# A change to a kernel

A Trainium2 kernel in raw Bass. Each change is traced through the code before it is run; then its result is given, and at the end why.

## The inputs

From the reference program:

~~~python
D_MODEL = 1024
BATCH = 1
SEQ = 256
DEPTH = 1
PLE_DIM = 256
EPS = 1e-6
GLA_HEADS = 4
GLA_DK = D_MODEL // 2 // GLA_HEADS
GLA_DV = D_MODEL // GLA_HEADS
GLA_RANK = 16
GLA_TAU = 16.0
GLA_CHUNK = 64
GLA_QK_W = GLA_HEADS * GLA_DK
GLA_V_W = GLA_HEADS * GLA_DV
ATT_GROUPS = ((128, 1), (512, 4), (2048, 16))
ATT_HEADS_PER_GROUP = 4
ATT_HEAD_DIM = 128
N_ATT_GROUPS = len(ATT_GROUPS)
N_ATT_HEADS = N_ATT_GROUPS * ATT_HEADS_PER_GROUP
ATT_W = ATT_HEADS_PER_GROUP * ATT_HEAD_DIM
ATT_BLOCK = 128
REL_BUCKETS = 32
REL_MAX_DIST = 2048
D_FF = 4 * D_MODEL
NEG_INF = -1e30
SPLIT_SIZES = (GLA_QK_W, GLA_QK_W, GLA_V_W, GLA_V_W, GLA_RANK,
               N_ATT_GROUPS * 3 * ATT_W, 2 * D_MODEL)
IN_COLS = sum(SPLIT_SIZES)
DEPTH_2 = 2
CHUNK = 64
N_MIXERS = 2
N_CONV_LAYERS = (DEPTH_2 + 1) // 2
N_MLA_LAYERS = DEPTH_2 // 2
D_FF_2 = 2816
FFN_RES_WEIGHT = 0.5
CONV_WIDTH = 31
N_HEADS = 8
QK_NOPE = 128
QK_ROPE = 64
V_HEAD = 128
Q_LORA = 512
KV_LORA = 256
Q_BLOCK = 128
def setup_inputs(seed=0):
    out = dict(first_inputs(seed))
    for name, value in second_inputs(seed + 1).items():
        if name != "x":
            out[name + "_2"] = value
    return out
def setup_inputs(seed=0):
    import zlib
    import numpy as np
    out = dict(_drawn_inputs(seed))
    spreads = {}
    factors = {'ln1': 3.483,
     'b_a': 3.555,
     'gla_gn': 7.559,
     'ln2': 3.054,
     'ln3': 54.508,
     'ffn_norm1_2': 5.117,
     'mix_norm_2': 4.343,
     'ffn_norm2_2': 5.973,
     'conv_norm_2': 4.15,
     'mla_q_norm_2': 8.0,
     'mla_kv_norm_2': 8.0,
     'final_norm_2': 8.084}
    for name, (base, spread) in spreads.items():
        noise = np.random.default_rng([zlib.crc32(name.encode()), seed]).standard_normal(out[name].shape)
        drawn = base * np.exp(spread * noise) if base else spread * noise
        out[name] = __import__('jax').numpy.asarray(drawn.astype(out[name].dtype))
    for name, factor in factors.items():
        out[name] = (out[name] * factor).astype(out[name].dtype)
    return out
~~~

## The kernel

This version passes the check below. Parts that the changes do not touch are left out, as marked.

~~~python
from contextlib import ExitStack
import numpy as np
import concourse.bass as bass
from concourse import mybir
F32 = mybir.dt.float32
F32R = mybir.dt.float32r
I32 = mybir.dt.int32
ACT = mybir.ActivationFunctionType
ALU = mybir.AluOpType
AX_X = mybir.AxisListType.X
P = 128
D = 1024
T = 256
NT = T // P
NC = D // P
EPS = 1e-6
# ... lines 17 to 23 stand in the diff
ATT_GROUPS = ((128, 1), (512, 4), (2048, 16))
ATT_G, ATT_H, HD = 3, 4, 128
# ... lines 26 to 29 left out
CONV_W = 31
MLA_H, NOPE, ROPE, VH, Q_LORA, KV_LORA = 8, 128, 64, 128, 512, 256
# ... lines 32 to 40 left out
GAIN_AT, _n = {}, 0
for _name, _c in GAINS:
    GAIN_AT[_name] = _n
# ... lines 44 to 73 left out
    def __init__(self, name, src, groups, kns, moving, evac, layout="F", width=W, loop=None):
        self.name, self.src, self.groups, self.kns = name, src, groups, kns
        self.moving, self.evac, self.layout, self.width, self.loop = moving, evac, layout, width, loop
# ... lines 77 to 81 left out
        first, per, turns = self.loop
# ... lines 83 to 85 left out
    def block(self, g, j):
        return self.block0 + g * len(self.kns) + j
def program(nc, a, out):
    with ExitStack() as ctx:
        def sb(name, shape, dt=F32):
            return ctx.enter_context(nc.sbuf_tensor(name, shape, dt))
        def sem(name):
            return ctx.enter_context(nc.semaphore(name))
        guard = nc.sbuf_tensor("plain", [P, 64, T], F32)
        plain = guard.__enter__()
        guard.__exit__(None, None, None)
        parts = sb("parts", [P, 32, 2, T], F32R)
# ... lines 98 to 102 left out
        val = sb("val", [P, 2, T])
        t1 = sb("t1", [P, 2, T])
        work = sb("work", [P, 5, T])
        t2, gated = work[:, 0:2, :], work[:, 2:4, :]
# ... lines 107 to 109 left out
        rstd = sb("rstd", [P, T])
# ... lines 111 to 113 left out
        ident = sb("ident", [P, P])
        ones = sb("ones", [P, P])
        tri = sb("tri", [P, P])
        flip = sb("flip", [P, P])
        gain = sb("gain", [P, GAIN_N])
        taps = sb("taps", [P, NC, CONV_W])
# ... lines 120 to 122 left out
        consts = sb("consts", [P, 2])
        blast = sb("blast", [P, 16])
        sbias = sb("sbias", [P, 2, ATT_G, T])
        logit = sb("logit", [P, 9 * P])
# ... lines 127 to 133 stand in the diff
        onehot = probT[0:REL_BUCKETS + 1, :]
        posi = t1[:, 1, :].bitcast(I32)
        bias_dram = nc.dram_tensor("bias_rows", (ATT_G, ATT_H, BIAS_N), F32, kind="Internal").ap()
# ... lines 137 to 142 stand in the diff
            return plain[:, u:u + n, :].rearrange("p a b -> p (a b)")
        def bcast(ap, n):
# ... lines 145 to 148 left out
        def cols(ap, at=0, width=W):
            v = rows(ap)
            return lambda g, k, n: [(0, width, v[:, k:k + n, bass.ds(g * width + at, width)])]
# ... lines 152 to 162 left out
        K8 = [4, 4]
        K22 = [3, 3, 3, 3, 3, 3, 2, 2]
        K32 = [4] * 8
        def from_xa(k):
            return xa[:, k, :, :]
        def from_parts(c):
            return lambda k: parts[:, c + k, :, :]
        phases = []
        def add(*args, **kw):
            phases.append(Phase(*args, **kw))
        add("ha", wide(w_in, COL_HA, P), 1, K8, from_xa, ("ha",), width=P)
        add("gla_q", cols(w_in, 0), 2, K8, from_xa, ("keep", 0))
# ... lines 175 to 190 stand in the diff
        def ffn(w, i, nxt):
            add(f"{w}_up{i}", pair_cols(a[f"{w}_w1_2"][i], a[f"{w}_w3_2"][i]), 2 * FF2 // W, K8, from_xa,
# ... lines 193 to 196 left out
        pw1 = a["conv_w_pw1_2"][0]
# ... lines 198 to 214 left out
        by = {p.name: p for p in phases}
# ... lines 216 to 235 left out
        after = {"w_out": "mlp1", "mlp2": "w_pg", "pw2": "ffn2_up0", "ffn1_down0": "pw1", "ffn2_down0": "ffn1_up1",
                 "ffn1_down1": "mla_a", "w_o": "ffn2_up1"}
        norms, pairs, sums = {}, {}, 0
# ... lines 239 to 244 left out
        pair_of = {"w_out": "mlp1", "mlp2": "w_pg", "w_pp": "ln_f", "ffn1_down0": "pw1", "pw2": "ffn2_up0",
                   "ffn2_down0": "ffn1_up1", "ffn1_down1": "mla_a", "w_o": "ffn2_up1", "ffn2_down1": "final"}
        norm_at = {"gla_q": "w_in", "mlp1": "mlp1", "w_pg": "w_pg", "ffn1_up0": "ffn1_up0", "pw1": "pw1",
# ... lines 248 to 253 stand in the diff
        s_p = sem("s_p")
        s_rel = sem("s_rel")
# ... lines 256 to 266 left out
        new_x = sem("new_x")
# ... lines 268 to 272 left out
        kept = sem("kept")
# ... lines 274 to 277 left out
        s_pe = sem("s_pe")
        s_dv = sem("s_dv")
        s_ac = sem("s_ac")
        order = {"pe": {}, "dv": {}, "ac": {}}
# ... lines 282 to 302 stand in the diff
            e.wait_ge(s_dv, order["dv"][n])
        def ac_did(e, n):
            e.wait_ge(s_ac, order["ac"][n])
        def locate(s):
            return blocks[s]
        block = ctx.enter_context(nc.Block())
        @block.sync
        def _(sp):
            at = 0
            for name, n in GAINS:
                v = a[name]
                v = v if len(v.shape) == 1 else v.rearrange("a n -> (a n)")
                sp.dma_start(gain_rows[at:at + n, :], v.rearrange("(c p) -> c p", p=P)).then_inc(s_rows, 16)
# ... lines 316 to 356 left out
        def _(pe):
# ... lines 358 to 401 left out
            def transpose_to(dst, src, n=P):
                return nc.tensor.transpose(dst, src, ident[0:n, 0:n])
# ... lines 404 to 426 left out
            def gla_step(k):
# ... lines 428 to 468 left out
                if k == 4:
# ... lines 470 to 483 left out
                    last.then_inc(s_pe, 1)
                if k == 5:
                    dv_did(pe, "osq")
                    for h in range(GLA_H):
                        for vh in range(2):
# ... lines 489 to 548 stand in the diff
                        with pe.Fori(0, turns) as i:
                            for g in groups:
                                product_group(p, g, i, len(groups), False)
                        continue
                    for g in groups:
                        product_group(p, g, None, 0, g == 0)
                        if g == 0 and p.name in norm_at:
# ... lines 556 to 566 stand in the diff
                                for t in range(NT):
                                    last = transpose_to(misc[:, 0, k * T + t * P:k * T + (t + 1) * P],
                                                        plain[:, 40 + t, k * P:(k + 1) * P])
# ... lines 570 to 579 stand in the diff
                    norm_sum_step("ckv", token=True)
                if p.name == "ukv_v":
                    pe.wait_ge(kept, by["ukv_v"].kept0 + 4)
                    for n in range(2):
                        for c in range(2):
                            last = mm(misc[:, n, c * T:(c + 1) * T], ropec[:, 1:1 + P], plain[:, 28 + 2 * n + c, :],
# ... lines 586 to 594 stand in the diff
                for t in range(NT):
                    n = k * NT + t
                    last = transpose_to(misc_flat[:, t * D + k * P:t * D + (k + 1) * P],
                                        plain[:, 8 + k, t * P:(t + 1) * P])
            last.then_inc(s_pe, 1)
        @block.scalar
        def _(act):
            act_fn = nc.scalar.activation
            mine = [0]
            def step(ins):
                mine[0] += 1
                ins.then_inc(actq, 1)
                act.wait_ge(actq, mine[0])
            sides = [0]
            def settle():
                sides[0] += 1
                act.wait_ge(s_ac, sides[0])
            def round_block(p, g, j, s0, i):
                slot, kn = s0 % RING, p.kns[j]
                act.wait_ge(raw_landed[s0 % RAW], lin(landed[s0], 16 * RING // RAW, i))
                if s0 >= RING:
                    act.wait_ge(used, lin(s0 - RING + 1, RING, i))
# ... lines 617 to 628 stand in the diff
                nch = p.width // P
                act.wait_ge(used, lin(p.block(g, len(p.kns) - 1) + 1, RING if i is not None else 0, i))
                if G >= 2:
                    act.wait_ge(val_done, lin(G - 1, per, i))
                nc.scalar.copy(lohalf[:, G % 2, 0:nch, :], ps[:, G % 2, 0:nch, T:2 * T]).then_inc(lohalf_done, 1)
            def square_pair(name, c, src):
                q = pairs[name][0] + c
                act.wait_ge(new_x, q + 1)
                if q >= 2:
                    act.wait_ge(summed, q - 1)
                act_fn(sq[:, q % 2, :, :], src, ACT.Square).then_inc(squared, 1)
# ... lines 640 to 665 left out
            def gla_step(k):
# ... lines 667 to 671 left out
                if k == 1:
                    dv_did(act, "b")
                    act_fn(flat(40, 4), flat(36, 4), ACT.Exp)
                    act_fn(flat(44, 4), flat(36, 4), ACT.Exp, scale=-1.0).then_inc(s_ac, 1)
# ... lines 676 to 678 left out
                    act_fn(flat(48, 4), flat(48, 4), ACT.Exp).then_inc(s_ac, 1)
                    settle()
                if k == 2:
                    pe_did(act, "koutT")
                    dv_did(act, "gla_in")
                    nc.scalar.copy(flat(40, 4), misc_flat[:, 1024:2048]).then_inc(s_ac, 1)
                    settle()
                if k == 4:
                    pe_did(act, "o")
                    nc.scalar.copy(flat(24, 8), misc_flat[:, :]).then_inc(s_ac, 1)
# ... lines 689 to 709 stand in the diff
                square_pair("w_in", c, x[:, 2 * c:2 * c + 2, :])
            dv_did(act, "trig")
            act_fn(sin[:, :], root[:, :], ACT.Sin, scale=0.5)
            act_fn(cos[:, :], rstd[:, :], ACT.Sin, scale=-0.5, bias=consts[:, 1:2]).then_inc(s_ac, 1)
            settle()
            for p in phases:
                for groups, turns in p.segments():
# ... lines 717 to 723 left out
                    for g in groups:
                        for j in range(len(p.kns)):
# ... lines 726 to 738 stand in the diff
                    for c in range(4):
                        square_pair("ffn1_up0", c, x[:, 2 * c:2 * c + 2, :])
                if p.name == "pw1":
# ... lines 742 to 745 left out
                    act_fn(units(10, 8), units(10, 8), ACT.Silu).then_inc(s_ac, 1)
                    settle()
                if p.name == "mla_kr":
# ... lines 749 to 756 stand in the diff
            vec = nc.vector
            TT, TS, STT = vec.tensor_tensor, vec.tensor_scalar, vec.scalar_tensor_tensor
            mine = [0]
            loop = [None, 0]
            def step(ins):
                mine[0] += 1
                ins.then_inc(dve, 1)
                v.wait_ge(dve, lin(mine[0], loop[1], loop[0]))
            def done(name, ins):
                ins.then_inc(s_dv, 1)
                v.wait_ge(s_dv, order["dv"][name])
            def keep(p, g, ins):
                ins.then_inc(kept, 1)
                v.wait_ge(kept, p.kept0 + g + 1)
            def rest_block(p, g, j, s0, i):
                slot, kn = s0 % RING, p.kns[j]
                v.wait_ge(hi_done, lin(s0 + 1, RING, i))
# ... lines 774 to 785 stand in the diff
                    ins = TS(dst[:, c, 0, :], src[:, c, :], gain[:, at + c:at + c + 1], None, ALU.mult)
# ... lines 787 to 790 left out
            def split(dst, src, n):
                step(vec.tensor_copy(dst[:, :, 0, :], src))
                TT(dst[:, :, 1, :], src, dst[:, :, 0, :].bitcast(F32), ALU.subtract).then_inc(ready, n)
            def norm_step(name, dst=rstd, token=False):
# ... lines 795 to 797 left out
                vec.reciprocal(dst[:, :], root[:, :]).then_inc(norm_read, 1)
# ... lines 799 to 805 left out
            def evacuate(p, g, i, per):
# ... lines 807 to 816 left out
                if kind == "keep_sq":
                    name, c = ("cq" if g < 2 else "ckv"), g % 2
                    TT(units(2 * g, 2), val[:, :, :], r2, ALU.mult).then_inc(new_x, 1)
                    v.wait_ge(new_x, pairs[name][0] + c + 1)
                if kind == "keep_tok":
                    for t in range(NT):
                        ins = TS(plain[:, p.evac[1] + 2 * g + t, :], val[:, t, :], rstd_tok[:, t:t + 1], None, ALU.mult)
                    keep(p, g, ins)
                if kind == "func":
# ... lines 826 to 828 left out
                    TT(t1[:, :, :], val[:, :, :], r2, ALU.mult).then_inc(gate_in, 1)
                    v.wait_ge(gate_in, n + 1)
                if kind in ("swiglu", "glu") and g % 2 == 0:
                    n = p.gate0 + g // 2
                    v.wait_ge(gate_out, lin(n, per // 2, i))
                    TT(t1[:, :, :], val[:, :, :], r2, ALU.mult).then_inc(gate_in, 1)
# ... lines 835 to 851 stand in the diff
                    u = p.evac[1] + 2 * g
                    step(TT(units(u, 2), val[:, :, :], units(u, 2), ALU.mult))
                if kind == "mix":
# ... lines 855 to 863 stand in the diff
                        split_gained(xa[:, 2 * g:2 * g + 2, :, :], xs, p.evac[2] + 2 * g, 2)
                if kind == "ple":
                    v.wait_ge(gate_out, by["w_pg"].gate0 + 4)
                    xs = x[:, 2 * g:2 * g + 2, :]
# ... lines 868 to 874 stand in the diff
                    pe_did(v, "z")
# ... lines 876 to 897 left out
                if k == 3:
# ... lines 899 to 901 left out
                    for n in (1, 2):
                        pe_did(v, f"upd{n}")
                        for h in range(GLA_H):
                            at = (n % 2) * 1024 + h * GLA_DV
                            ins = STT(plain[:, 52 + n * 4 + h, :], plain[:, 48 + n * 4 + h, :],
# ... lines 907 to 909 left out
                if k == 4:
                    ac_did(v, "o")
                    done("osq", TT(flat(32, 8), flat(24, 8), flat(24, 8), ALU.mult))
# ... lines 913 to 920 stand in the diff
                        at = GAIN_AT["gla_gn"] + c
# ... lines 922 to 939 stand in the diff
            pe_did(v, "tapsT")
            done("taps", vec.tensor_copy(taps[:, :, :], ps[:, 0, 1, 0:256].rearrange("p (c j) -> p c j", c=NC)
                                         [:, :, 0:CONV_W]))
# ... lines 943 to 946 left out
            for c in range(4):
                pe_did(v, f"xT{c}")
                vec.tensor_copy(x[:, 2 * c:2 * c + 2, :], misc[:, c, :].rearrange("p (k t) -> p k t", k=2)
                                ).then_inc(new_x, 1)
                v.wait_ge(new_x, c + 1)
                split_gained(xa[:, 2 * c:2 * c + 2, :, :], x[:, 2 * c:2 * c + 2, :], GAIN_AT["ln1"] + 2 * c, 2)
# ... lines 953 to 959 stand in the diff
            step(vec.tensor_copy(ang, posi))
# ... lines 961 to 970 left out
            step(TS(cos[:, :], ang, -2.0, 1.0, ALU.mult, ALU.add))
# ... lines 972 to 986 stand in the diff
                                for j in range(len(p.kns)):
# ... lines 988 to 993 left out
                    for g in groups:
# ... lines 995 to 998 left out
                        if p.name == "w_pg" and g == 2:
                            pe_did(v, "pT")
# ... lines 1001 to 1014 stand in the diff
                    for c in range(4):
                        xs = x[:, 2 * c:2 * c + 2, :]
                        step(TT(t2[:, :, :], xs, bcast(rstd[:, :], 2), ALU.mult))
                        at = GAIN_AT["ln_f"] + 2 * c
                        TS(x[:, 2 * c, :], t2[:, 0, :], gain[:, at:at + 1], None, ALU.mult)
                        TS(x[:, 2 * c + 1, :], t2[:, 1, :], gain[:, at + 1:at + 2], None, ALU.mult
                           ).then_inc(new_x, 1)
                        v.wait_ge(new_x, pairs["ffn1_up0"][0] + c + 1)
# ... lines 1023 to 1040 stand in the diff
                        at = GAIN_AT["conv_norm_2"] + c
                        ins = STT(plain[:, 10 + c, :], plain[:, 10 + c, :], gain[:, at:at + 1], rstd[:, :],
# ... lines 1043 to 1049 left out
                    done("cqn", vec.tensor_copy(stat[:, 6:7], consts[:, 0:1]))
                    norm_step("ckv", rstd2, token=True)
                    split_gained(parts[:, 8:10, :, :], units(4, 2), GAIN_AT["mla_kv_norm_2"], 2)
                    done("ckvn", vec.tensor_copy(stat[:, 6:7], consts[:, 0:1]))
                if p.name == "ukv_v":
                    for n in range(2):
# ... lines 1056 to 1060 left out
                        ins = TT(q, q, t1[:, :, :], ALU.add)
# ... lines 1062 to 1065 left out
                    step(TT(t1[:, 0, :], misc[:, 2, 0:T], sin[:, :], ALU.mult))
                    step(TT(plain[:, 6, :], plain[:, 6, :], cos[:, :], ALU.mult))
# ... lines 1068 to 1075 stand in the diff
                at = GAIN_AT["final_norm_2"] + c
                ins = STT(plain[:, 8 + c, :], x[:, c, :], gain[:, at:at + 1], rstd[:, :], ALU.mult, ALU.mult)
# ... lines 1078 to 1081 left out
        def _(pl):
            gp = nc.gpsimd
            mine = [0]
            def step(ins):
                mine[0] += 1
                ins.then_inc(pool, 1)
                pl.wait_ge(pool, mine[0])
# ... lines 1089 to 1158 left out
~~~

## The check

Each version is built for the chip and then run in the instruction-level simulator with its race detector on. The run must end, and the outputs must be finite and agree with the reference within bounds. A version can fail by a data race, a semaphore race, a deadlock, NaN or inf, wrong values, a read of memory that it has not written, or a refusal by the build. The simulator fills memory that was never written with NaN and refuses most reads of bytes that still belong to an earlier tile. The race detector takes semaphore waits and drains, with what follows from them, as order. Queue order serves between TensorE's matmuls and transposes, except in the row-tile case below; on another engine it does not order a compute instruction's write after an earlier compute instruction's read, whatever the distance. It also counts as data races, when nothing orders them, two engines on one PSUM bank and 32-partition quadrant, reads included; two matmuls from different row tiles of one tiling mode into one bank and quadrant; and two Pool instructions in which different Q7 cores both read or both write the same 16 partitions, the cores being counted from each operand's start partition. A wait on an engine's compute instruction covers its earlier compute instructions. Most reads of SBUF or PSUM bytes last written under another tensor's name are refused, padding included.

## Change 1, to the kernel above

~~~diff
--- before.py
+++ after.py
@@ -17,7 +17,8 @@
 W = 256
 RAW = 4
 RING = 8
-AHEAD = 5
+ROUND_AHEAD = 7
+REST_AHEAD = 5
 PLE = 256
 GLA_H, GLA_DK, GLA_DV, GLA_RANK, GLA_CHUNK = 4, 128, 256, 16, 64
 GLA_QK, GLA_V = GLA_H * GLA_DK, GLA_H * GLA_DV
@@ -127,7 +128,7 @@
         probT = work[:, :, :].rearrange("p a b -> p (a b)")[:, 0:9 * P]
         wa2 = sbias[0:GLA_RANK + 1, 1, 0:2, :].rearrange("p a b -> p (a b)")
         ha = sbias[0:32, 1, 2, :]
-        stat = sb("stat", [P, 8])
+        stat = sb("stat", [P, 16])
         gain_rows = logit[0:GAIN_N, 0:P]
         dw_rows = logit[0:CONV_W, P:P + D]
         relrow = t1[0:REL_BUCKETS + 1, 0, 0:ATT_G * ATT_H]
@@ -137,6 +138,12 @@
         ps = ctx.enter_context(nc.psum_tensor("ps", [P, 2, 2, 512], F32))
         misc = ctx.enter_context(nc.psum_tensor("misc", [P, 4, 512], F32))
         misc_flat = misc[:, :, :].rearrange("p a b -> p (a b)")
+        def diag(c, j):
+            n = (c - 5) * CONV_W + j
+            if n < 9:
+                return logit[:, n * P:(n + 1) * P]
+            n -= 9
+            return plain[:, 18 + n // 2, (n % 2) * P:(n % 2 + 1) * P]
         def units(u, n=1):
             return plain[:, u:u + n, :]
         def flat(u, n=1):
@@ -175,16 +182,17 @@
         add("gla_k", cols(w_in, GLA_QK), 2, K8, from_xa, ("keep", 4))
         add("gla_v", cols(w_in, 2 * GLA_QK), 4, K8, from_xa, ("keep_tok", 8), layout="T")
         add("hr", cols(w_in, 2 * GLA_QK + GLA_V), 4, K8, from_xa, ("func", ACT.Silu, 16))
-        for g in range(ATT_G):
+        for g in (2, 0, 1):
             at, u = COL_ATT + g * 3 * ATT_W, 24 + 12 * g
             add(f"att_q{g}", cols(w_in, at), 2, K8, from_xa, ("keep", u, float(HD) ** -0.5))
             add(f"att_k{g}", cols(w_in, at + ATT_W), 2, K8, from_xa, ("keep", u + 4))
             add(f"att_v{g}", cols(w_in, at + 2 * ATT_W), 2, K8, from_xa, ("keep_tok", u + 8), layout="T")
         add("gates", cols(w_in, COL_GATE), 8, K8, from_xa, ("func", ACT.Sigmoid, 0))
-        add("y_gla", cols(a["w_o_gla"][0]), 4, K8, from_parts(12), ("times", 0))
-        add("y_att", cols(a["w_o_attn"][0]), 4, [4], from_parts(20), ("mix", 0, 8, 24))
-        add("w_out", cols(a["w_out"][0]), 4, K8, from_parts(24), ("resid", 1.0, GAIN_AT["ln2"]))
-        add("mlp1", cols(a["w_mlp1"][0]), 16, K8, from_xa, ("relu2",), loop=(1, 4, 3))
+        add("y_gla", cols(a["w_o_gla"][0]), 4, K8, lambda k: parts[:, (12 if k < 4 else 14) + k, :, :], ("times", 0))
+        add("y_att", cols(a["w_o_attn"][0]), 4, [4], from_parts(24), ("mix", 0, 8))
+        add("w_out", cols(a["w_out"][0]), 4, K8, lambda k: parts[:, (8 if k < 4 else 24) + k, :, :],
+            ("resid", 1.0, GAIN_AT["ln2"]))
+        add("mlp1", cols(a["w_mlp1"][0]), 16, K8, from_xa, ("relu2",), loop=(4, 4, 2))
         add("mlp2", cols(a["w_mlp2"][0]), 4, K32, from_parts(0), ("resid", 1.0, GAIN_AT["ln3"]))
         add("w_pg", cols(a["w_pg"][0]), 4, K8, from_xa, ("func", ACT.Sigmoid, 0))
         add("w_pp", cols(a["w_pp"][0]), 4, [2], from_parts(16), ("ple", 0))
@@ -248,6 +256,19 @@
                    "ffn2_up0": "ffn2_up0", "ffn1_up1": "ffn1_up1", "mla_a": "mla_a", "ffn2_up1": "ffn2_up1",
                    "ha": "w_in"}
         del norm_at["gla_q"]
+        upad = flat(0, 9)[:, 0:NC * (T + CONV_W - 1)].rearrange("p (c t) -> p c t", c=NC)
+        def softmax_places(ng, par):
+            n, at = ng * P, par * 3 * P
+            return (logit[:, at:at + n], logit[:, at + n:at + 3 * n], probT[:, at:at + n],
+                    probT[:, at + n:at + 3 * n], stat[:, 8 * par:8 * par + 6])
+        def logit_banks(ng, par):
+            if ng == 1:
+                return misc[:, par, 0:P], misc[:, par, P:3 * P]
+            return misc[:, 0, 0:ng * P], misc_flat[:, 512:512 + 2 * ng * P]
+        def probT_banks(ng, par):
+            if ng == 1:
+                return misc[:, 2 + par, 0:P], misc[:, 2 + par, P:3 * P]
+            return logit_banks(ng, par)
         s_rows = sem("s_rows")
         s_setup = sem("s_setup")
         s_x = sem("s_x")
@@ -282,21 +303,29 @@
         def name_steps(engine, names):
             for n in names:
                 order[engine][n] = len(order[engine]) + 1
-        heads = [f"att{h}" for h in range(ATT_H)]
-        mheads = [f"mla{h}" for h in range(MLA_H)]
+        def one_ahead(first, others):
+            names = [f"mla0.{first}"]
+            for h in range(MLA_H):
+                names += [f"mla{h + 1}.{first}"] if h + 1 < MLA_H else []
+                names += [f"mla{h}.{s}" for s in others]
+            return names
         name_steps("pe", ["gainT", "tapsT", "rel"] + [f"xT{c}" for c in range(4)]
-                   + ["z", "cum", "scores", "koutT", "upd0", "upd1", "upd2", "o", "osum"]
-                   + [f"{h}.{s}" for h in heads for s in ("qk", "pT", "pv")]
-                   + ["pT"] + ["rope_q0", "rope_q1", "rope_k"]
-                   + [f"{h}.{s}" for h in mheads for s in ("qk", "pT", "pv")] + ["outT"])
+                   + ["z", "cum", "scores", "koutT", "upd0", "upd1", "upd2", "o", "osum", "att0.qk"]
+                   + [n for h in range(3) for n in (f"att{h}.pT", f"att{h}.pv", f"att{h + 1}.qk")]
+                   + ["att3.pT", "att3.pv", "pT", "conv5", "conv6", "conv7", "rope_q0", "rope_q1", "rope_k"]
+                   + one_ahead("qk", ("pT", "pv")) + ["outT"])
+        mla_dv = ["mla0.max"]
+        for h in range(MLA_H):
+            mla_dv += [f"mla{h + 1}.max"] if h + 1 < MLA_H else []
+            mla_dv += [f"mla{h}.norm"] + ([f"mla{h - 1}.o"] if h else [])
         name_steps("dv", ["gain", "taps", "rel", "trig", "setup", "z", "abs", "log", "b", "blast", "gla_in", "attn"]
                    + ["st0", "st1", "st2", "osq", "og"]
-                   + [f"{h}.{s}" for h in heads for s in ("max", "norm", "o")]
-                   + ["ple_free", "lnf", "conv", "convn", "cqn", "ckvn", "rope_q", "rope_k"]
-                   + [f"{h}.{s}" for h in mheads for s in ("max", "norm", "o")] + ["final", "out"])
+                   + [f"att{h}.{s}" for h in range(ATT_H) for s in ("max", "norm", "o")]
+                   + ["ple_free", "lnf", "glu", "conv", "convn", "cqn", "ckvn", "rope_q", "rope_k"]
+                   + mla_dv + ["mla7.o", "final", "out"])
         name_steps("ac", ["trig", "log", "expb", "expd", "ktok", "o", "oroot"]
-                   + [f"{h}.{s}" for h in heads for s in ("exp", "pT")]
-                   + ["conv"] + [f"{h}.{s}" for h in mheads for s in ("exp", "pT")])
+                   + [f"att{h}.{s}" for h in range(ATT_H) for s in ("exp", "pT")]
+                   + ["diag5", "diag6", "diag7", "conv"] + one_ahead("exp", ("pT",)))
         def pe_did(e, n):
             e.wait_ge(s_pe, order["pe"][n])
         def dv_did(e, n):
@@ -489,60 +518,61 @@
                             last = mm(misc_flat[:, h * T:(h + 1) * T], ones[:, :], plain[:, 32 + 2 * h + vh, :],
                                       start=(vh == 0), stop=(vh == 1), skip_group_check=True)
                     last.then_inc(s_pe, 1)
-            def attend(name, step, ng, qk, value, bias):
+            def attend(name, step, ng, qk, value, bias, masked=0, par=0):
+                l0, l1, p0, p1, _ = softmax_places(ng, par)
                 if step == "qk":
+                    o0, o1 = logit_banks(ng, par)
                     for g in range(ng):
-                        for t, o in ((0, misc[:, 0, g * P:(g + 1) * P]),
-                                     (1, misc[:, 1 + g // 2, (g % 2) * T:(g % 2) * T + T])):
+                        for t, o in ((0, o0[:, g * P:(g + 1) * P]), (1, o1[:, g * T:(g + 1) * T])):
                             terms = qk(g)
                             for n, (q, k) in enumerate(terms):
                                 mm(o, q[:, t * P:(t + 1) * P], k[:, 0:(t + 1) * P], start=(n == 0), stop=False,
                                    skip_group_check=True)
-                            last = mm(o, flip[:, :], bias[:, g, (1 - t) * P:T], start=False, stop=True,
+                            m = masked * t
+                            last = mm(o[:, m:], flip[:, :], bias[:, g, (1 - t) * P + m:T], start=False, stop=True,
                                       skip_group_check=True)
                     last.then_inc(s_pe, 1)
                 if step == "pT":
                     dv_did(pe, f"{name}.norm")
-                    for n in range(3 * ng):
-                        o = misc[:, 0, n * P:(n + 1) * P] if n < ng else misc_flat[:, 512 + (n - ng) * P:
-                                                                                   512 + (n - ng + 1) * P]
-                        last = transpose_to(o, logit[:, n * P:(n + 1) * P])
+                    o0, o1 = probT_banks(ng, par)
+                    for o, l, tiles in ((o0, l0, ng), (o1, l1, 2 * ng)):
+                        for n in range(tiles):
+                            last = transpose_to(o[:, n * P:(n + 1) * P], l[:, n * P:(n + 1) * P])
                     last.then_inc(s_pe, 1)
                 if step == "pv":
                     ac_did(pe, f"{name}.pT")
-                    o = misc[:, 3, 0:T]
+                    o = misc[:, 3, 0:T] if ng > 1 else ps[:, 0, par, 0:T]
                     for g in range(ng):
-                        mm(o[:, 0:P], value(g, 0), probT[:, g * P:(g + 1) * P], start=(g == 0), stop=False,
+                        mm(o[:, 0:P], value(g, 0), p0[:, g * P:(g + 1) * P], start=(g == 0), stop=False,
                            skip_group_check=True)
                     for g in range(ng):
                         for t in range(NT):
-                            n = ng + 2 * g + t
-                            last = mm(o[:, P:T], value(g, t), probT[:, n * P:(n + 1) * P],
+                            n = 2 * g + t
+                            last = mm(o[:, P:T], value(g, t), p1[:, n * P:(n + 1) * P],
                                       start=False, stop=(g == ng - 1 and t == 1), skip_group_check=True)
                     last.then_inc(s_pe, 1)
             def att_head(h, step):
                 if step == "qk":
                     pe.wait_ge(s_bias[h % 2], 16 * (h // 2 + 1))
                     if h == 0:
-                        pe.wait_ge(kept, by["att_v2"].kept0 + 2)
+                        pe.wait_ge(kept, by["att_v1"].kept0 + 2)
                         dv_did(pe, "og")
-                    else:
-                        dv_did(pe, f"att{h - 1}.o")
+                if step == "pv" and h:
+                    dv_did(pe, f"att{h - 1}.o")
                 attend(f"att{h}", step, ATT_G, lambda g: [(plain[:, 24 + 12 * g + h, :], plain[:, 28 + 12 * g + h, :])],
                        lambda g, t: plain[:, 32 + 12 * g + 2 * (h // 2) + t, (h % 2) * P:(h % 2) * P + P],
                        sbias[:, h % 2, :, :])
             def mla_head(h, step):
-                if step == "qk":
-                    if h == 0:
-                        dv_did(pe, "rope_k")
-                    else:
-                        dv_did(pe, f"mla{h - 1}.o")
+                if step == "qk" and h == 0:
+                    dv_did(pe, "rope_k")
+                if step == "pv" and h >= 2:
+                    dv_did(pe, f"mla{h - 2}.o")
                 r = (h % 2) * ROPE
                 attend(f"mla{h}", step, 1,
                        lambda g: [(plain[:, 20 + h, :], plain[:, 32 + h, :]),
                                   (plain[r:r + ROPE, 28 + h // 2, :], plain[r:r + ROPE, 6, :])],
                        lambda g, t: plain[:, 40 + 2 * (h // 2) + t, (h % 2) * P:(h % 2) * P + P],
-                       sbias[:, 0, 0:1, :])
+                       sbias[:, 0, 0:1, :], P, h % 2)
             for p in phases:
                 for groups, turns in p.segments():
                     if turns is not None:
@@ -556,11 +586,10 @@
                             norm_sum_step(norm_at[p.name], token=p.name == "ha")
                         if p.name == "hr":
                             gla_step(g)
-                        if p.name == "gates" and g % 2 == 0:
-                            att_head(g // 2, "qk")
-                        if p.name == "gates" and g % 2 == 1:
-                            att_head(g // 2, "pT")
-                            att_head(g // 2, "pv")
+                        if (p.name == "gates" and g % 2 == 0 and g) or (p.name == "y_gla" and g == 0):
+                            att_head(g // 2 - 1 if g else 3, "pv")
+                        if p.name == "gates":
+                            att_head(g // 2, "pT" if g % 2 else "qk")
                         if p.name == "w_pg" and g == 2:
                             pe.wait_ge(s_p, 16)
                             for k in range(2):
@@ -570,10 +599,18 @@
                             last.then_inc(s_pe, 1)
                 if p.name == "hr":
                     gla_step(4)
+                if p.name == "att_q2":
                     gla_step(5)
                 if p.name == "w_pp":
                     norm_sum_step("ln_f")
                 if p.name == "pw1":
+                    dv_did(pe, "glu")
+                    for c in range(5, NC):
+                        ac_did(pe, f"diag{c}")
+                        for j in range(CONV_W):
+                            last = mm(misc[:, c - 5, 0:T], diag(c, j), upad[:, c, j:j + T],
+                                      start=(j == 0), stop=(j == CONV_W - 1), skip_group_check=True)
+                        last.then_inc(s_pe, 1)
                     norm_sum_step("conv")
                 if p.name == "mla_kr":
                     norm_sum_step("cq")
@@ -586,9 +623,12 @@
                                       start=(c == 0), stop=(c == 1), skip_group_check=True)
                         last.then_inc(s_pe, 1)
                     mm(misc[:, 2, 0:T], ropec[:, 1:1 + P], plain[:, 6, :], start=True, stop=True).then_inc(s_pe, 1)
+                    mla_head(0, "qk")
                     for h in range(MLA_H):
-                        for step in ("qk", "pT", "pv"):
-                            mla_head(h, step)
+                        if h + 1 < MLA_H:
+                            mla_head(h + 1, "qk")
+                        mla_head(h, "pT")
+                        mla_head(h, "pv")
             norm_sum_step("final")
             dv_did(pe, "final")
             for k in range(NC):
@@ -617,12 +657,12 @@
                 nc.scalar.copy(wsplit[:, slot, 0:kn, 0, 0:p.width], raw[:, s0 % RAW, 0:kn, 0:p.width]
                                ).then_inc(hi_done, 1)
             def ahead(p, g, j, i):
-                s = p.block(g, j) + AHEAD
+                s = p.block(g, j) + ROUND_AHEAD
                 if i is None:
                     if s < len(blocks):
                         round_block(*locate(s), s, None)
                 else:
-                    o = g * len(p.kns) + j + AHEAD
+                    o = g * len(p.kns) + j + ROUND_AHEAD
                     round_block(p, o // len(p.kns), o % len(p.kns), s, i)
             def take_lohalf(p, g, i, per):
                 G = p.group0 + g
@@ -689,21 +729,24 @@
                     settle()
                 if k == 5:
                     pe_did(act, "osum")
-                    act_fn(flat(48, 4), misc_flat[:, 0:1024], ACT.Sqrt, bias=consts[:, 0:1], scale=1.0 / GLA_DV
+                    act_fn(flat(44, 4), misc_flat[:, 0:1024], ACT.Sqrt, bias=consts[:, 0:1], scale=1.0 / GLA_DV
                            ).then_inc(s_ac, 1)
                     settle()
-            def attend(name, ng):
-                n0 = ng * P
-                dv_did(act, f"{name}.max")
-                act_fn(logit[:, 0:n0], misc[:, 0, 0:n0], ACT.Exp, bias=stat[:, 2:3], accum_out=stat[:, 4:5])
-                act_fn(logit[:, n0:3 * n0], misc_flat[:, 512:512 + 2 * n0], ACT.Exp, bias=stat[:, 3:4],
-                       accum_out=stat[:, 5:6]).then_inc(s_ac, 1)
-                settle()
-                pe_did(act, f"{name}.pT")
-                nc.scalar.copy(probT[:, 0:n0], misc[:, 0, 0:n0])
-                nc.scalar.copy(probT[:, n0:3 * n0], misc_flat[:, 512:512 + 2 * n0]).then_inc(s_ac, 1)
-                settle()
-            for s in range(AHEAD):
+            def attend(name, ng, what, par=0):
+                l0, l1, p0, p1, st = softmax_places(ng, par)
+                if what == "exp":
+                    dv_did(act, f"{name}.max")
+                    o0, o1 = logit_banks(ng, par)
+                    act_fn(l0, o0, ACT.Exp, bias=st[:, 2:3], accum_out=st[:, 4:5])
+                    act_fn(l1, o1, ACT.Exp, bias=st[:, 3:4], accum_out=st[:, 5:6]).then_inc(s_ac, 1)
+                    settle()
+                if what == "pT":
+                    pe_did(act, f"{name}.pT")
+                    o0, o1 = probT_banks(ng, par)
+                    nc.scalar.copy(p0, o0)
+                    nc.scalar.copy(p1, o1).then_inc(s_ac, 1)
+                    settle()
+            for s in range(ROUND_AHEAD):
                 round_block(*locate(s), s, None)
             act.wait_ge(const_ready, 1)
             for c in range(4):
@@ -726,13 +769,22 @@
                             ahead(p, g, j, None)
                         if g == 0 and p.name in norm_at:
                             norm_step(norm_at[p.name], token=p.name == "ha")
+                        if p.name == "gates" and g % 2 == 1:
+                            attend(f"att{g // 2}", ATT_G, "exp")
+                        if (p.name == "gates" and g % 2 == 0 and g) or (p.name == "y_gla" and g == 0):
+                            attend(f"att{g // 2 - 1 if g else 3}", ATT_G, "pT")
                         evacuate(p, g, None, 0)
                         if p.name == "hr":
                             gla_step(g)
-                        if p.name == "gates" and g % 2 == 1:
-                            attend(f"att{g // 2}", ATT_G)
+                        if p.name == "pw1" and g in (1, 3, 5):
+                            c = 5 + g // 2
+                            for j in range(CONV_W):
+                                last = act_fn(diag(c, j), ident[:, :], ACT.Copy, scale=taps[:, c, j:j + 1])
+                            last.then_inc(s_ac, 1)
+                            settle()
                 if p.name == "hr":
                     gla_step(4)
+                if p.name == "att_q2":
                     gla_step(5)
                 if p.name == "w_pp":
                     norm_step("ln_f")
@@ -749,8 +801,11 @@
                     norm_step("cq", Q_LORA)
                     norm_step("ckv", KV_LORA, token=True)
                 if p.name == "ukv_v":
+                    attend("mla0", 1, "exp", 0)
                     for h in range(MLA_H):
-                        attend(f"mla{h}", 1)
+                        if h + 1 < MLA_H:
+                            attend(f"mla{h + 1}", 1, "exp", (h + 1) % 2)
+                        attend(f"mla{h}", 1, "pT", h % 2)
             norm_step("final")
         @block.vector
         def _(v):
@@ -774,12 +829,12 @@
                 TT(wsplit[:, slot, 0:kn, 1, 0:p.width], raw[:, s0 % RAW, 0:kn, 0:p.width],
                    wsplit[:, slot, 0:kn, 0, 0:p.width].bitcast(F32), ALU.subtract).then_inc(lo_done, 1)
             def ahead(p, g, j, i):
-                s = p.block(g, j) + AHEAD
+                s = p.block(g, j) + REST_AHEAD
                 if i is None:
                     if s < len(blocks):
                         rest_block(*locate(s), s, None)
                 else:
-                    o = g * len(p.kns) + j + AHEAD
+                    o = g * len(p.kns) + j + REST_AHEAD
                     rest_block(p, o // len(p.kns), o % len(p.kns), s, i)
             def split_gained(dst, src, at, n):
                 for c in range(n):
@@ -835,17 +890,17 @@
                     v.wait_ge(gate_in, lin(n + 1, per // 2, i))
                 if kind in ("swiglu", "glu") and g % 2 == 1:
                     n, c = p.gate0 + g // 2, lin(g - 1, per, i)
-                    step(TT(t2[:, :, :], val[:, :, :], r2, ALU.mult))
+                    if kind == "glu":
+                        step(TT(t2[:, :, :], val[:, :, :], r2, ALU.mult))
                     v.wait_ge(gate_out, lin(n + 1, per // 2, i))
                     if kind == "glu":
                         step(TT(upad[:, g - 1:g + 1, CONV_W - 1:], t2[:, :, :], gated[:, :, :], ALU.mult))
                     else:
-                        step(TT(t2[:, :, :], t2[:, :, :], gated[:, :, :], ALU.mult))
+                        step(TT(t2[:, :, :], val[:, :, :], gated[:, :, :], ALU.mult))
                         split(parts[:, bass.ds(c, 2), :, :], t2[:, :, :], 2)
                 if kind == "relu2":
                     c = lin(2 * g, 2 * per, i)
-                    step(STT(t1[:, :, :], val[:, :, :], 0.0, r2, ALU.max, ALU.mult))
-                    step(TT(t2[:, :, :], t1[:, :, :], t1[:, :, :], ALU.mult))
+                    step(STT(t2[:, :, :], val[:, :, :], 0.0, val[:, :, :], ALU.max, ALU.mult))
                     split(parts[:, bass.ds(c, 2), :, :], t2[:, :, :], 2)
                 if kind == "times":
                     v.wait_ge(gate_out, by["gates"].gate0 + 8)
@@ -855,9 +910,14 @@
                     u, w = p.evac[1] + 2 * g, p.evac[2] + 2 * g
                     step(TT(t2[:, :, :], val[:, :, :], units(w, 2), ALU.mult))
                     step(TT(t2[:, :, :], t2[:, :, :], units(u, 2), ALU.add))
-                    split(parts[:, p.evac[3] + 2 * g:p.evac[3] + 2 * g + 2, :, :], t2[:, :, :], 2)
+                    c = (8 if g < 2 else 24) + 2 * g
+                    split(parts[:, c:c + 2, :, :], t2[:, :, :], 2)
                 if kind == "resid":
                     xs = x[:, 2 * g:2 * g + 2, :]
+                    if p.name == "mlp2" or "_down" in p.name:
+                        if g == 0 and p.name == "mlp2":
+                            step(TT(rstd[:, :], rstd[:, :], rstd[:, :], ALU.mult))
+                        step(TT(val[:, :, :], val[:, :, :], r2, ALU.mult))
                     STT(xs, val[:, :, :], p.evac[1], xs, ALU.mult, ALU.add).then_inc(new_x, 1)
                     v.wait_ge(new_x, pairs[pair_of[p.name]][0] + g + 1)
                     if p.evac[2] is not None:
@@ -868,7 +928,6 @@
                     step(TT(t2[:, :, :], val[:, :, :], units(2 * g, 2), ALU.mult))
                     TT(xs, xs, t2[:, :, :], ALU.add).then_inc(new_x, 1)
                     v.wait_ge(new_x, pairs[pair_of[p.name]][0] + g + 1)
-            upad = flat(0, 9)[:, 0:NC * (T + CONV_W - 1)].rearrange("p (c t) -> p c t", c=NC)
             def gla_step(k):
                 b3 = flat(36, 4).rearrange("p (h c t) -> p h c t", h=GLA_H, c=4)
                 if k == 0:
@@ -913,8 +972,8 @@
                 if k == 5:
                     v.wait_ge(gate_out, by["hr"].gate0 + 4)
                     ac_did(v, "oroot")
-                    step(vec.reciprocal(flat(48, 4), flat(48, 4)))
-                    rg = plain[:, 48:52, :].unsqueeze(2).to_broadcast([P, 4, 2, T])
+                    step(vec.reciprocal(flat(44, 4), flat(44, 4)))
+                    rg = plain[:, 44:48, :].unsqueeze(2).to_broadcast([P, 4, 2, T])
                     o4 = flat(24, 8).rearrange("p (h v t) -> p h v t", h=4, v=2)
                     step(TT(o4, o4, rg, ALU.mult))
                     for c in range(NC):
@@ -922,18 +981,22 @@
                         ins = STT(units(16 + c)[:, 0, :], units(24 + c)[:, 0, :], gain[:, at:at + 1],
                                   units(16 + c)[:, 0, :], ALU.mult, ALU.mult)
                     done("og", ins)
-            def attend(name, ng, dst):
-                n0 = ng * P
-                pe_did(v, f"{name}.qk")
-                vec.tensor_reduce(stat[:, 0:1], misc[:, 0, 0:n0], AX_X, ALU.max)
-                step(vec.tensor_reduce(stat[:, 1:2], misc_flat[:, 512:512 + 2 * n0], AX_X, ALU.max))
-                done(f"{name}.max", TS(stat[:, 2:4], stat[:, 0:2], -1.0, None, ALU.mult))
-                ac_did(v, f"{name}.exp")
-                step(vec.reciprocal(stat[:, 0:2], stat[:, 4:6]))
-                TS(logit[:, 0:n0], logit[:, 0:n0], stat[:, 0:1], None, ALU.mult)
-                done(f"{name}.norm", TS(logit[:, n0:3 * n0], logit[:, n0:3 * n0], stat[:, 1:2], None, ALU.mult))
-                pe_did(v, f"{name}.pv")
-                done(f"{name}.o", vec.tensor_copy(dst, misc[:, 3, 0:T]))
+            def attend(name, ng, what, dst=None, par=0):
+                l0, l1, _, _, st = softmax_places(ng, par)
+                if what == "max":
+                    pe_did(v, f"{name}.qk")
+                    o0, o1 = logit_banks(ng, par)
+                    vec.tensor_reduce(st[:, 0:1], o0, AX_X, ALU.max)
+                    step(vec.tensor_reduce(st[:, 1:2], o1, AX_X, ALU.max))
+                    done(f"{name}.max", TS(st[:, 2:4], st[:, 0:2], -1.0, None, ALU.mult))
+                if what == "norm":
+                    ac_did(v, f"{name}.exp")
+                    step(vec.reciprocal(st[:, 0:2], st[:, 4:6]))
+                    TS(l0, l0, st[:, 0:1], None, ALU.mult)
+                    done(f"{name}.norm", TS(l1, l1, st[:, 1:2], None, ALU.mult))
+                if what == "o":
+                    pe_did(v, f"{name}.pv")
+                    done(f"{name}.o", vec.tensor_copy(dst, misc[:, 3, 0:T] if ng > 1 else ps[:, 0, par, 0:T]))
             v.wait_ge(const_ready, 1)
             pe_did(v, "gainT")
             done("gain", vec.tensor_copy(gain[:, :], ps[:, 0, 0, 0:GAIN_N]))
@@ -953,7 +1016,7 @@
                 if c == 0:
                     for s in range(3):
                         rest_block(*locate(s), s, None)
-            for s in range(3, AHEAD):
+            for s in range(3, REST_AHEAD):
                 rest_block(*locate(s), s, None)
             ang, turn = val[:, 0, :], val[:, 1, :]
             v.wait_ge(s_setup, 16 * 6)
@@ -972,15 +1035,15 @@
             done("setup", vec.tensor_copy(sin[:, :], turn))
             for p in phases:
                 if p.name == "y_gla":
-                    split(parts[:, 12:20, :, :], units(16, 8), 8)
-                    split(parts[:, 20:24, :, :], units(60, 4), 4)
+                    split(parts[:, 12:16, :, :], units(16, 4), 4)
+                    split(parts[:, 18:22, :, :], units(20, 4), 4)
                 if p.name == "pw1":
                     v.wait_ge(used, p.block0)
                     step(vec.memset(upad[:, :, 0:CONV_W - 1], 0.0))
                 for groups, turns in p.segments():
                     if turns is not None:
                         base = mine[0]
-                        per_turn = {"relu2": 3 * 4, "swiglu": 3 * 2}[p.evac[0]]
+                        per_turn = {"relu2": 2 * 4, "swiglu": 2 * 2}[p.evac[0]]
                         with v.Fori(0, turns) as i:
                             loop[:] = [i, per_turn]
                             for g in groups:
@@ -1001,14 +1064,20 @@
                             done("ple_free", vec.tensor_copy(units(44, 2), misc[:, 0, :].rearrange(
                                 "p (k t) -> p k t", k=2)))
                             split(parts[:, 16:18, :, :], units(44, 2), 2)
+                        if p.name == "gates" and g % 2 == 1:
+                            attend(f"att{g // 2}", ATT_G, "max")
+                            attend(f"att{g // 2}", ATT_G, "norm")
                         evacuate(p, g, None, 0)
                         if p.name == "hr":
                             gla_step(g)
-                        if p.name == "gates" and g % 2 == 1:
-                            h = g // 2
-                            attend(f"att{h}", ATT_G, plain[:, 60 + h, :])
+                        if (p.name == "gates" and g % 2 == 0 and g) or (p.name == "y_gla" and g == 0):
+                            h = g // 2 - 1 if g else 3
+                            attend(f"att{h}", ATT_G, "o", plain[:, 60 + h, :])
+                            if h == 3:
+                                split(parts[:, 24:28, :, :], units(60, 4), 4)
                 if p.name == "hr":
                     gla_step(4)
+                if p.name == "att_q2":
                     gla_step(5)
                 if p.name == "w_pp":
                     norm_step("ln_f")
@@ -1023,18 +1092,27 @@
                         split_gained(xa[:, 2 * c:2 * c + 2, :, :], xs, GAIN_AT["ffn_norm1_2"] + 2 * c, 2)
                     done("lnf", vec.tensor_copy(stat[:, 6:7], consts[:, 0:1]))
                 if p.name == "pw1":
-                    for c in range(NC):
-                        o = plain[:, 10 + c, :]
-                        step(TS(o, upad[:, c, 0:T], taps[:, c, 0:1], None, ALU.mult))
-                        for j in range(1, CONV_W):
-                            ins = STT(o, upad[:, c, j:j + T], taps[:, c, j:j + 1], o, ALU.mult, ALU.add)
-                            if j < CONV_W - 1:
-                                step(ins)
-                        if c % 2:
-                            ins.then_inc(new_x, 1)
-                            v.wait_ge(new_x, pairs["conv"][0] + c // 2 + 1)
-                        else:
-                            step(ins)
+                    done("glu", vec.tensor_copy(stat[:, 6:7], consts[:, 0:1]))
+                    for some in ((0, 1, 2), (3, 4)):
+                        for j in range(CONV_W):
+                            for c in some:
+                                o = plain[:, 10 + c, :]
+                                if j:
+                                    v.wait_ge(dve, mine[0] - len(some) + 1)
+                                    ins = STT(o, upad[:, c, j:j + T], taps[:, c, j:j + 1], o, ALU.mult, ALU.add)
+                                else:
+                                    ins = TS(o, upad[:, c, 0:T], taps[:, c, 0:1], None, ALU.mult)
+                                mine[0] += 1
+                                ins.then_inc(dve, 1)
+                        v.wait_ge(dve, mine[0])
+                        if some[0] == 0:
+                            vec.tensor_copy(stat[:, 8:9], consts[:, 0:1]).then_inc(new_x, 1)
+                    pe_did(v, "conv5")
+                    vec.tensor_copy(plain[:, 15, :], misc[:, 0, 0:T]).then_inc(new_x, 1)
+                    pe_did(v, "conv7")
+                    vec.tensor_copy(units(16, 2), misc[:, 1:3, 0:T]).then_inc(new_x, 1)
+                    vec.tensor_copy(stat[:, 9:10], consts[:, 0:1]).then_inc(new_x, 1)
+                    v.wait_ge(new_x, pairs["conv"][0] + 4)
                     done("conv", vec.tensor_copy(stat[:, 6:7], consts[:, 0:1]))
                     norm_step("conv")
                     for c in range(NC):
@@ -1068,8 +1146,14 @@
                     step(vec.memset(sbias[:, 0, 0, :], 0.0))
                     step(vec.memset(sbias[P - MLA_CHUNK:P, 0, 0, P + MLA_CHUNK:T], NEG))
                     done("rope_k", TT(plain[:, 6, :], plain[:, 6, :], t1[:, 0, :], ALU.add))
+                    attend("mla0", 1, "max")
                     for h in range(MLA_H):
-                        attend(f"mla{h}", 1, plain[:, 48 + h, :])
+                        if h + 1 < MLA_H:
+                            attend(f"mla{h + 1}", 1, "max", par=(h + 1) % 2)
+                        attend(f"mla{h}", 1, "norm", par=h % 2)
+                        if h:
+                            attend(f"mla{h - 1}", 1, "o", plain[:, 47 + h, :], (h - 1) % 2)
+                    attend("mla7", 1, "o", plain[:, 55, :], 1)
                     split(parts[:, 0:8, :, :], units(48, 8), 8)
             norm_step("final")
             for c in range(NC):
~~~

### Trace

1. The hunks, in order.
- `AHEAD` splits into `ROUND_AHEAD = 7` (ScalarE) and `REST_AHEAD = 5` (VectorE); `RING = 8`, `RAW = 4`.
- `stat` grows to 16 columns.
- `diag(c, j)`: 93 blocks in `logit` and `plain[:, 18:60]`.
- Phase order `att 2, 0, 1`; new `parts` indices; `mlp1` loop `(4, 4, 2)`.
- `upad` moves up; `softmax_places`, `logit_banks`, `probT_banks` are added.
- New step lists for `s_pe`, `s_dv`, `s_ac`.
- TensorE: `attend` with parity and mask; `gla_step(5)` after `att_q2`; conv matmuls into `misc` banks 0 to 2; MLA one head ahead.
- ScalarE: `oroot` into `flat(44, 4)`; split `attend`; `diag` writes.
- VectorE: `rstd` deferred to `resid`; new splits; interleaved conv; split `attend`.

2. Look-ahead. At the `ahead` of block s, ScalarE rounds block s+7 and waits `used >= s+7-8+1 = s`, which needs block s-1 consumed. The raw slot of s+7 last held s+3, and VectorE rests s+3 at its `ahead` of block s-2. That dependency points backwards. In the prologue, `round_block` 4 to 6 need rests 0 to 2, which VectorE issues at `c == 0`, before ScalarE's squares matter. `mlp1` loops groups 4 to 11; the largest `o` is 23+7 = 30, group 15, plus 8 blocks in turn 1, handled through `lin`. The weight DMA and `segments` lines are left out.

3. Step names against issue order. TensorE: qk0 (g0), pT0 (g1), pv0 and qk1 (g2), through pT3 (g7), pv3 (`y_gla` g0), as listed. VectorE: max0, norm0 (g1), o0 (g2), through o3. ScalarE: exp0 (g1), pT0 (g2), through pT3, diag5 to diag7, conv. The MLA lists match the loops. `per_turn`: `relu2` has one `step` plus one in `split`, 2×4; `swiglu` likewise on odd groups, 2×2. Both agree.

4. Does `gla_step(5)` collide with `att_q2`? With g = 2, u = 48, so `att_q2` writes units 48 to 51; `oroot` now uses 44 to 47. `osq` (32 to 39) and `o` (24 to 31) are overwritten by `att_q0` onward, which VectorE evacuates after `done("og", ins)`. `og` follows `oroot`, which follows `osum`. ScalarE's write of 44 to 47 waits `osum`, after VectorE's `osq`. The first qk waits `by["att_v1"].kept0 + 2`, the last attention phase. Ordered.

5. Gates attention, banks 0 to 3. qk1 overwrites banks 0 to 2, which ScalarE read in `att0.pT`. pv0 precedes qk1 on TensorE and begins with `ac_did(pe, f"{name}.pT")`. pv1 into bank 3 waits `att0.o`. exp1 writes `logit` after `att1.max`, after qk1, after TensorE's pT0. ScalarE's pT1 rewrites `probT` after TensorE's pT1, later than pv0. Deadlock: TensorE at g1 waits norm0; VectorE and ScalarE do max, exp and norm before `evacuate(g1)` and need only qk0. No cycle among these lines.

6. Does `probT` clash with `t2` and `gated`? All alias `work`; `probT` covers 1152 columns, `t2` the first 512. `y_gla` ("times") writes only units. pv3 reads `probT` at `y_gla` g0. The next `t2` write is "mix" in `y_att`, after VectorE's `att3.o`, which waits `att3.pv`. The tail of the "func" evacuation is left out.

7. `parts` indices. `y_gla` reads 12 to 15, then 14+k = 18 to 21, matching the two splits. `y_att` reads 24 to 27, split after `att3.o`. "mix" writes 8, 10, 28, 30; `w_out` reads 8 to 11 and 24+k = 28 to 31. The three sets are disjoint. The `ready` total is still 12, in consuming order. `mlp1` overwrites them after `w_out` products complete.

8. Deferred scaling. `relu2` stores relu(val)·val, lacking rstd². `mlp2` g0 squares `rstd` and multiplies `val` by `r2`. The next norm into `rstd` is at `w_pg` g0, later in VectorE's stream. `swiglu` drops one `r2`, restored in `_down`. The factors agree; the line defining `r2` is left out. Unscaled values stay well inside fp32.

9. `diag`. n runs 0 to 92; n-9 up to 83 gives unit 18+41 = 59. `upad` takes 8×286 = 2288 of 2304 columns in units 0 to 8, and outputs take 10 to 17. Disjoint. ScalarE writes at `pw1` g1, after `evacuate`, whose waits on VectorE come after the reads of units 44 and 45 and after the attention of `att0` to `att3`. The Trainium skill, "ScalarE: Activation LUTs", allows a per-partition pointer as scale. Each matmul group waits `glu` and `diag{c}`, owns a bank and opens with `start`. The taps line up with the VectorE formula.

10. Conv chains. For (0, 1, 2), the instruction at j = 1, c = 0 has `mine[0]` = base+3 and waits base+1, its own j = 0 write. For (3, 4) it waits base+2-2+1, again its predecessor. Closed by `v.wait_ge(dve, mine[0] - len(some) + 1)`.

11. `new_x` in the conv. Count 1 follows units 10 to 12; count 2 is the unit 15 copy, after 13 and 14 were waited for; count 3 writes 16 and 17; count 4 is the dummy. Pair c reads units 10+2c and 11+2c at count c+1: pair 1 needs 12, 13; pair 2 needs 14, 15; pair 3 needs 16, 17. All are covered. All four increments come from one engine, and the Trainium skill, "PSUM — Partial Sum Buffer", gives the VectorE queue as strict FIFO. The dummies write `stat` columns 8 and 9, apart from column 6.

12. Can `norm_sum_step("conv")` write a bank that VectorE is reading? VectorE reads bank 0 after `conv5` and banks 1 and 2 after `conv7`; TensorE's norm sum comes after `conv7` in its queue. Nothing printed orders these two. If nothing else orders them, a sum target in `misc` banks 0 to 2 would collide; bank 3 would not. The target lines are left out.

13. MLA pipeline. qk(h+1) writes bank (h+1)%2, last read by exp(h-1). TensorE's pT(h-1) waited norm(h-1), which waited that exp. qk0 and qk1 follow `dv_did(pe, "rope_k")`, after VectorE's rope reads. pT(h) writes bank 2+par; pv(h-2) waited ScalarE's pT(h-2). pv(h) writes `ps[:, 0, par]` after `mla{h - 2}.o`; for h = 0, 1, `rope_k` follows the last evacuation. Same-bank readers: max precedes exp through `dv_did`. VectorE's max1 (bank 1) beside exp0 (bank 0) is a different bank.

14. MLA parity buffers. `stat` columns 0 to 5 and 8 to 13. max(h+1) rewrites the columns norm(h-1) read, behind its `done`. exp(h+1) rewrites `logit` read by TensorE's pT(h-1); ScalarE's pT(h-1) waited for it. `probT` of parity par is rewritten after TensorE's pT(h), later than pv(h-2). Written-bits: `o1`'s `start` clears bank par after `o0` is complete; the rope term and the bias onto `o[:, 128:]` then accumulate. The skipped bias columns hold zero by the memset. pv's second half finds its bits cleared and overwrites first. The rope matmul for odd heads starts at partition 64 with 64 rows, as before, and shares a bank only with full-row matmuls.

15. Weighing. No printed line gives a certain fault. The open point is step 12, a possible bank race resting on omitted lines. The riskiest printed access is qk(h+1) overwriting the logit bank one head ahead, closed by `dv_did(pe, f"{name}.norm")` in pT(h-1). The forecast is a pass, with a data race the likeliest alternative.

Verdict before the run: it passes the check (chance of passing: 62 in 100).

### Result

The version passed the check.

## Why change 1 passed

A near version failed with a data race:

~~~text
PsumBankConflict: PSUM bank conflict (core 0): DVE READ(misc) and the earlier PE WRITE(misc) both use PSUM bank 4, partitions 0-31, and nothing orders them: the earlier instruction is PE instruction #4364 and engine DVE is only synchronized with PE instructions through #4333.
Prior Instruction I-5735 :  PE Matmult out=[dt.float32@misc_set+256:[[2048, 128], [1, 256]]] in=[dt.float32@plain_set+1746:[[16384, 128], [1, 256]], dt.float32@plain_set+11264:[[16384, 128], [1, 128]]] start_tensor_calc=False stop_tensor_calc=True tile_size=(128, 128) tile_position=(0, 0)  update:S[s_pe]++1
[cut]
~~~

From that version to this one:

~~~diff
--- before.py
+++ after.py
@@ -609,5 +609,5 @@
                         ac_did(pe, f"diag{c}")
                         for j in range(CONV_W):
-                            last = mm(misc_flat[:, (c - 5) * T:(c - 4) * T], diag(c, j), upad[:, c, j:j + T],
+                            last = mm(misc[:, c - 5, 0:T], diag(c, j), upad[:, c, j:j + T],
                                       start=(j == 0), stop=(j == CONV_W - 1), skip_group_check=True)
                         last.then_inc(s_pe, 1)
@@ -1111,6 +1111,5 @@
                     vec.tensor_copy(plain[:, 15, :], misc[:, 0, 0:T]).then_inc(new_x, 1)
                     pe_did(v, "conv7")
-                    vec.tensor_copy(units(16, 2), misc_flat[:, T:3 * T].rearrange("p (c t) -> p c t", c=2)
-                                    ).then_inc(new_x, 1)
+                    vec.tensor_copy(units(16, 2), misc[:, 1:3, 0:T]).then_inc(new_x, 1)
                     vec.tensor_copy(stat[:, 9:10], consts[:, 0:1]).then_inc(new_x, 1)
                     v.wait_ge(new_x, pairs["conv"][0] + 4)
~~~

The weakest place is the new TensorE convolution. `misc` is `[P, 4, 512]` fp32, so `misc[:, n, :]` is one 2 KiB bank. `mm(misc[:, c - 5, 0:T], diag(c, j), ...)` gives c = 5, 6, 7 the banks `misc[:, 0]`, `misc[:, 1]` and `misc[:, 2]`. VectorE copies `misc[:, 0, 0:T]` after `pe_did(v, "conv5")` alone, while TensorE may still be running c = 6 and 7. That is safe only because those groups write other banks. The copy of `misc[:, 1:3, 0:T]` waits for `conv7`.

In the near version `misc_flat[:, (c - 5) * T:(c - 4) * T]` put c = 6 at columns 256 to 511, the second half of the bank holding c = 5. The message names I-5735: a 256-column write at `misc_set+256` with `stop_tensor_calc=True` and `S[s_pe]++1`, the last tap of c = 6. VectorE is synchronized through #4333, and 4364 − 4333 = 31 = `CONV_W`. The message is cut before it names the read; the copy into `plain[:, 15, :]` is the only VectorE read of `misc` between the waits on `conv5` and `conv7`.

The rule stands in the message and in the Trainium skill, "PSUM — Partial Sum Buffer": two engines on one bank and quadrant collide even at disjoint columns. The chip is not run.

The trace in hindsight. Step 2 miscounts the `mlp1` loop. A turn holds four groups (`loop=(4, 4, 2)`, `per_turn` 2 × 4), so `o` reaches 7 × 2 + 1 + 7 = 22, group 11. The figure 30, group 15, already includes the 8 blocks of turn 1; adding them again would pass the phase's 32 blocks. The last clause of step 14 is inexact: the rope matmuls of t = 0 and t = 1 both write bank `par`, but they come from one row tile, so the conclusion holds. Step 9 decided it: each conv group "owns a bank". It did not set the copy after `conv5` against the still-running c = 6 group, the pair the near version broke on; step 15 named the MLA logit bank as riskiest instead. The doubt of step 12, `norm_sum_step("conv")` against VectorE's reads of `misc` banks 0 to 2, is settled for the simulator: the race detector reported nothing. Steps 2, 6, 8 and 12 rested on left-out lines (weight DMA and `segments`, the "func" tail, `r2`, the sum target). Step 9's claim that the `diag` writes follow the reads of units 44 and 45 rested on ScalarE's unprinted `evacuate`.

To carry over. When matmul groups are added whose results another engine copies out of PSUM one group at a time, turn each output offset into a 512-column bank. Check that no group still running after the reader's wait writes the bank being read, even at other columns.
